# A change to a kernel

A Trainium2 kernel in Tile for eight cores. Each change is traced through the code before it is run; then its result is given, and at the end why.

## The inputs

From the reference program:

~~~python
D_MODEL = 2048
BATCH = 1
SEQ = 256
DEPTH = 2
N_META = 16
ATTN_HEADS = 16
ATTN_HEAD_DIM = 64
ATTN_WIDTH = ATTN_HEADS * ATTN_HEAD_DIM
Q_BLOCK = 128
CONV_WIDTH = D_MODEL - ATTN_WIDTH
CONV_K = 3
PROJ_WIDTH = 3 * ATTN_WIDTH + ATTN_HEADS + 3 * CONV_WIDTH
S5_GROUP = 16
S5_GROUPS = D_MODEL // S5_GROUP
S5_STATE = 64
S5_MIN_DECAY = 1e-4
S5_DT_MIN = 1e-3
S5_DT_MAX = 1e-1
FFN_HIDDEN = int(math.ceil(8 * D_MODEL / 3 / 256) * 256)
NORM_EPS = 1e-6
N_EVEN = (DEPTH + 1) // 2
N_ODD = DEPTH // 2
kernel_name = "fox_shortconv_s5_hybrid_trunk"
~~~

The reference program's inputs, by name, type and shape, before any split over the cores:

~~~text
x: bfloat16 [1, 256, 2048]
meta_tokens: bfloat16 [16, 2048]
norm_g: bfloat16 [2, 4, 2048]
ab_w_in: bfloat16 [1, 2048, 6160]
ab_b_f: bfloat16 [1, 16]
ab_conv_w: bfloat16 [1, 3, 1024]
ab_conv_b: bfloat16 [1, 1024]
ab_w_o: bfloat16 [1, 2048, 2048]
s5_a_re: bfloat16 [1, 128, 64]
s5_a_im: bfloat16 [1, 128, 64]
s5_log_step: bfloat16 [1, 128]
s5_b_re: bfloat16 [1, 128, 64, 16]
s5_b_im: bfloat16 [1, 128, 64, 16]
s5_c_re: bfloat16 [1, 128, 16, 64]
s5_c_im: bfloat16 [1, 128, 16, 64]
s5_d: bfloat16 [1, 2048]
s5_w_glu1: bfloat16 [1, 2048, 2048]
s5_w_glu2: bfloat16 [1, 2048, 2048]
ffn_w_gate: bfloat16 [2, 2048, 5632]
ffn_w_up: bfloat16 [2, 2048, 5632]
ffn_w_down: bfloat16 [2, 5632, 2048]
~~~

## The kernel

This version passes the check below. Parts that the changes do not touch are left out, as marked.

~~~python
import numpy as np
from concourse import mybir, bass
from concourse.masks import make_identity
AF = mybir.ActivationFunctionType
ALU = mybir.AluOpType
AX = mybir.AxisListType
BF = mybir.dt.bfloat16
F32 = mybir.dt.float32
AXES = ("core_a", "core_b", "hbm")
L = 272
LR = 256
NCH = 34
LNEXP = "natural_log_exp_and_others"
EPS = 1e-6
def input_shard_spec():
    ax = AXES
    return {
        "ab_b_f": (None, ax),
        "ab_conv_w": (None, None, ax),
        "ab_conv_b": (None, ax),
        "ab_w_o": (None, None, ax),
        "s5_a_re": (None, ax, None),
# ... lines 23 to 30 left out
        "s5_w_glu2": (None, None, ax),
        "ffn_w_gate": (None, None, ax),
        "ffn_w_up": (None, None, ax),
        "ffn_w_down": (None, None, ax),
    }
def _consts():
    c = np.zeros((128, 266 + 44), np.float32)
    p = np.arange(128)
    c[:, 0:128] = np.where(p[None, :] <= p[:, None], 0.0, -1e30)
    for g in range(8):
        c[:, 128 + g] = (p // 16 == g)
    for a in range(2):
        c[:, 136 + a] = (p // 64 == a)
    c[:, 138:266] = ((p[:, None] % 32) // 16 == p[None, :] // 64)
    for a in range(2):
        c[:, 308 + a] = ((p % 32) // 16 == a)
    c[:, 266:275] = np.arange(9)
    c[:, 275:308] = 8.0 * np.arange(1, 34)
    e = np.zeros((24, 3, 128), np.float32)
    for i in range(3):
        e[i::3, i] = 1.0 / 2048.0
    return c, e
def kernel(tc, ins, outs):
    nc = tc.nc
    V, S, P, T, SY = nc.vector, nc.scalar, nc.gpsimd, nc.tensor, nc.sync
    GROUP = [list(range(8))]
    out = outs[0]
    def tt(eng, o, a, b, op):
        return eng.tensor_tensor(out=o, in0=a, in1=b, op=op)
    def mul(eng, o, a, b):
        return tt(eng, o, a, b, ALU.mult)
    def add(eng, o, a, b):
        return tt(eng, o, a, b, ALU.add)
    def sub(eng, o, a, b):
        return tt(eng, o, a, b, ALU.subtract)
    def ts(eng, o, a, s1, op0, s2=None, op1=None):
        if op1 is None:
            return eng.tensor_scalar(out=o, in0=a, scalar1=s1, scalar2=None, op0=op0)
        return eng.tensor_scalar(out=o, in0=a, scalar1=s1, scalar2=s2, op0=op0, op1=op1)
    def stt(o, a, s, b, op0, op1, **kw):
        return V.scalar_tensor_tensor(out=o, in0=a, scalar=s, in1=b, op0=op0, op1=op1, **kw)
    def act(o, a, f, **kw):
        return S.activation(out=o, in_=a, func=f, **kw)
    import contextlib
    stack = contextlib.ExitStack()
    with stack:
        cp = stack.enter_context(tc.sbuf_pool(name="const", bufs=1))
# ... lines 78 to 81 left out
        def big(tag, name, shape, dt=BF):
            return ap_.tile(shape, dt, name=name, tag="big" + tag, bufs=1)
        def f2(name, shape=None, dt=F32):
            return ap_.tile(shape or [128, 2, L], dt, name=name, tag="f2", bufs=5)
        def f1(name, shape=None, dt=F32):
            return ap_.tile(shape or [128, L], dt, name=name, tag="f1", bufs=13)
        def hb(name, shape=None, dt=BF):
            return ap_.tile(shape or [128, L], dt, name=name, tag="hb", bufs=8)
        def c1(name, shape, dt=F32):
            return ap_.tile(shape, dt, name=name, tag="c1", bufs=6)
        pp = stack.enter_context(tc.psum_pool(name="ps", bufs=1))
        def acc(name, dt=F32):
            return pp.tile([128, 512 if dt == F32 else 1024], dt, name=name, tag="acc", bufs=6)
        def msc(name, dt=F32):
            return pp.tile([128, 512 if dt == F32 else 1024], dt, name=name, tag="ms", bufs=2)
        stack.enter_context(tc.manual_schedule())
        wj = cp.tile([128, 512], BF, name="wj")
        def warm(n, bank=None):
            ps = (bank or msc)("warm")
            for _ in range(n):
                T.matmul(ps[:, :], lhsT=wj[:, 0:128], rhs=wj[:, :], start=True, stop=True)
        V.memset(wj[:], 0.0)
        pid = nc.partition_id()
        chain = []
        after = []
        SYNC = mybir.DependencyInfo(mybir.DependencyClass.Sync, mybir.DependencyReason.DATA)
        def ld(out, in_, w=4):
            i = SY.dma_start(out=out, in_=in_)
            while after:
                tc.add_manual_dep(i.ins, after.pop().ins.name, SYNC, reason="loads after a send")
            if len(chain) >= w:
                tc.add_manual_dep(i.ins, chain[-w].ins.name, SYNC, reason="bounded loads")
            chain.append(i)
        x01 = big("A", "x01", [128, 2, 2048])
        u0 = big("C", "u0", [128, 16, L])
        xj = big("B", "xj", [128, 2, 2048])
        xt = [x01[:, 0, :], x01[:, 1, :]]
        x2g = xj[:, 0, 0:256]
        junk = xj[:, 1, :]
        x = ins["x"][0]
        glt = cp.tile([128, 128], BF, name="glt")
        SY.dma_start(out=xt[0][0:16, :], in_=ins["meta_tokens"][:, :])
        SY.dma_start(out=xt[0][16:128, :], in_=x[0:112, :])
        SY.dma_start(out=glt[:], in_=ins["norm_g"].rearrange("l n (k p) -> (l n k) p", p=128))
        SY.dma_start(out=xt[1][:, :], in_=x[112:240, :])
        SY.dma_start(out=x2g, in_=x[240:256, :].rearrange("t (g f) -> g t f", g=8))
        carr, earr = _consts()
        ctab = nc.inline_tensor(carr)
        etab = nc.inline_tensor(earr)
        cst = cp.tile([128, carr.shape[1]], F32, name="cst")
        selst = cp.tile([24, 3, 128], F32, name="selst")
        maskg = cst[:, 128:136]
        padm = cst[:, 136:138]
        maskw = cst[:, 138:266]
        nvec = cst[:, 266:308]
        mwc = cst[:, 308:310]
        wi = ins["ab_w_in"][0].rearrange("(k p) c -> p k c", p=128)
        wfg = cp.tile([128, 16, 2], BF, name="wfg")
        w8 = [dp.tile([128, 16, 256], BF, name=f"win{i}", offset=8192 * i) for i in range(3)]
        colb = {"q": 0, "k": 1024, "v": 2048, "gc": 3072 + 16 + 1024, "xc": 3072 + 16 + 2048, "gb": 3072 + 16}
        slot = {"q": (0, 0), "k": (0, 1), "v": (1, 0), "gc": (1, 1), "xc": (2, 0), "gb": (2, 1)}
        def load_in(n):
            i, h = slot[n]
            SY.dma_start(out=w8[i][:, :, h * 128:(h + 1) * 128], in_=wi[:, :, bass.ds(pid * 128 + colb[n], 128)])
        SY.dma_start(out=wfg[:], in_=wi[:, :, bass.ds(pid * 2 + 3072, 2)])
        load_in("q")
        bfc = cp.tile([2, 1], BF, name="bfc")
        SY.dma_start(out=bfc[:], in_=ins["ab_b_f"].rearrange("o h -> h o"))
        s5ab = cp.tile([16, 128], BF, name="s5ab")
        SY.dma_start(out=s5ab[0:8, :], in_=ins["s5_a_re"][0].rearrange("(q r) p -> q (r p)", r=2))
        SY.dma_start(out=s5ab[8:16, :], in_=ins["s5_a_im"][0].rearrange("(q r) p -> q (r p)", r=2))
        lsb = cp.tile([128, 8], BF, name="lsb")
        lsv = ins["s5_log_step"].rearrange("o (q r) -> r o q", r=2)
        for r in range(2):
            SY.dma_start(out=lsb[64 * r:64 * r + 64, :], in_=lsv[r].broadcast_to([64, 8]))
        load_in("k")
        SY.dma_start(out=cst[:], in_=ctab[:, :])
        SY.dma_start(out=selst[:], in_=etab[:, :, :])
        load_in("v")
        load_in("gc")
        cwc = cp.tile([128, 4], BF, name="cwc")
        SY.dma_start(out=cwc[:, 0:3], in_=ins["ab_conv_w"][0].rearrange("j c -> c j"))
        SY.dma_start(out=cwc[:, 3:4], in_=ins["ab_conv_b"].rearrange("o c -> c o"))
        load_in("xc")
        xo = ap_.tile([128, 3, 256], BF, name="xo", tag="KB", bufs=1)
        oc = bass.ds(pid * 256, 256)
        wo = big("A", "wo", [128, 16, 256])
        wov = ins["ab_w_o"][0].rearrange("(k p) c -> p k c", p=128)
        bw = cp.tile([128, 2, 8, 16], BF, name="bw")
        cw_in = cp.tile([128, 2, 2, 64], BF, name="cw_in")
        dcol = cp.tile([128, 2], BF, name="dcol")
        g13b = cp.tile([128, 256], BF, name="g13b")
        small = [(xo[0:16, 0], ins["meta_tokens"][:, oc]), (xo[16:128, 0], x[0:112, oc]),
                 (xo[:, 1], x[112:240, oc]), (xo[0:16, 2], x[240:256, oc])]
        for ri, n in enumerate(("s5_b_re", "s5_b_im")):
            bv = ins[n][0].rearrange("(q r) p h -> r p q h", r=2)
            small += [(bw[64 * r:64 * r + 64, ri], bv[r]) for r in range(2)]
        for ri, n in enumerate(("s5_c_re", "s5_c_im")):
            small.append((cw_in[:, ri], ins[n][0].rearrange("(t g) h p -> (g h) t p", t=2)))
        small.append((dcol[:], ins["s5_d"][0].rearrange("(t p) -> p t", p=128)))
        for o_, i_ in small[:4]:
            SY.dma_start(out=o_, in_=i_)
        load_in("gb")
        for o_, i_ in small[4:]:
            SY.dma_start(out=o_, in_=i_)
        for h in range(4):
            ld(out=wo[:, 4 * h:4 * h + 4], in_=wov[:, 4 * h:4 * h + 4])
        class FfnW:
            def __init__(self, l):
                self.l = l
                self.wgu = wp.tile([128, 16, 1408], BF, name=f"wgu{l}", tag="wgu")
                self.gv = ins["ffn_w_gate"][l].rearrange("(k p) c -> p k c", p=128)
                self.uv = ins["ffn_w_up"][l].rearrange("(k p) c -> p k c", p=128)
            def hidden(self, *groups, ks=(0, 4, 8, 12), w=4):
                wgu, gv, uv = self.wgu, self.gv, self.uv
                for c0, c1_ in groups:
                    for k in ks:
                        ld(out=wgu[:, k:k + 4, c0:c1_], in_=gv[:, k:k + 4, c0:c1_], w=w)
                        ce = min(c1_, 640)
                        ld(out=wgu[:, k:k + 4, 768 + c0:768 + ce], in_=uv[:, k:k + 4, c0:ce], w=w)
            def down(self):
                l = self.l
                ld(out=self.wgu[:, :, 704:768], in_=self.uv[:, :, 640:704])
                if l == 1:
                    ld(out=g13b[:], in_=ins["norm_g"][1, 3:4, bass.ds(pid * 256, 256)].broadcast_to([128, 256]))
                wd = self.wd = dp.tile([128, 44, 256], BF, name=f"wd{l}", offset=0)
                dv = ins["ffn_w_down"][l].rearrange("(r c) n -> c r n", r=8)
                for t in range(5):
                    for r in (0, 4):
                        ld(out=wd[:, 8 * t + r:8 * t + r + 4, :], in_=dv[128 * t:128 * t + 128, r:r + 4])
                for r in range(8):
                    ld(out=wd[16 * r:16 * r + 16, 40:44, :],
                       in_=ins["ffn_w_down"][l, 704 * r + 640:704 * r + 704].rearrange("(a p) n -> p a n", a=4), w=8)
        G0, G1, G2 = (0, 256), (256, 512), (512, 704)
        F0 = FfnW(0)
        F0.hidden(G0, ks=(0,), w=2)
        identb = cp.tile([128, 128], BF, name="identb")
        make_identity(nc, identb[:])
        identf = cp.tile([128, 128], F32, name="identf")
        P.tensor_copy(out=identf[:], in_=identb[:])
        onesf = cp.tile([128, 128], F32, name="onesf")
        V.memset(onesf[:], 1.0)
        maskb = cp.tile([128, 128], BF, name="maskb")
        invd = cp.tile([8, 128], F32, name="invd")
        V.memset(invd[:], 1.0 / 2048.0)
        onesb = cp.tile([128, 1], BF, name="onesb")
        V.memset(onesb[:], 1.0)
        e3 = cp.tile([128, 3, 3], BF, name="e3")
# ... lines 230 to 232 left out
        epsc = cp.tile([128, 1], F32, name="epsc")
        V.memset(epsc[:], EPS)
        ones1 = f1("ones1", [2, L])
        V.memset(ones1[:], 1.0)
        hpi = cp.tile([128, 1], F32, name="hpi")
        V.memset(hpi[:], float(np.pi / 2))
        sel = cp.tile([66, 2, 128], BF, name="sel")
        negc3 = hb("negc3", [66, L])
        P.memset(negc3[:], 0.0)
        P.memset(sel[:], 0.0)
        for h in range(2):
            for b in (0, 32, 64):
                P.tensor_copy(out=sel[b:b + 2, h, :], in_=identf[b:b + 2, b + h:b + h + 1].to_broadcast([2, 128]))
        zc = f1("zc", [128, L + 2])
        P.memset(zc[:, 0:2], 0.0)
        S.preload_act_table_set(LNEXP)
        t8 = lambda n: cp.tile([128, 8], F32, name=n)
        MAGIC = 12582912.0
        P1, P2 = 6.28125, 0.0019350051879882812
        P3 = float(2 * np.pi - P1 - P2)
        def s5_a():
            abp = msc("abp", BF)
            T.transpose(abp[:, 0:16], s5ab[:], identb[0:16, 0:16])
            ab = cp.tile([128, 2, 8], F32, name="ab")
            S.copy(out=ab[:].rearrange("p a b -> p (a b)"), in_=abp[:, 0:16])
            lam = t8("lam")
            ts(P, lam[:], ab[:, 0], -1e-4, ALU.min)
            dl = t8("dl")
            act(dl[:], lsb[:], AF.Exp)
            x1, ang = t8("x1"), t8("ang")
            mul(P, x1[:], lam[:], dl[:])
            mul(P, ang[:], ab[:, 1], dl[:])
            kq, rg = t8("kq"), t8("rg")
            ts(P, kq[:], ang[:], float(1.0 / (2 * np.pi)), ALU.mult)
            ts(P, kq[:], kq[:], MAGIC, ALU.add)
            ts(P, kq[:], kq[:], -MAGIC, ALU.add)
            for c in (P1, P2, P3):
                ts(P, rg[:], kq[:], -c, ALU.mult)
                add(P, ang[:], ang[:], rg[:])
            ts(P, ang[:], ang[:], 3.1415925, ALU.min, -3.1415925, ALU.max)
            mn = cp.tile([128, 9, 8], F32, name="mn")
            mul(P, mn[:], nvec[:, 0:9].unsqueeze(2).to_broadcast([128, 9, 8]), x1[:].unsqueeze(1).to_broadcast([128, 9, 8]))
            return ab, lam, x1, ang, mn
        def s5_t(ab, lam, x1, ang, mn):
            at = cp.tile([128, 42, 8], F32, name="at")
            kt = f2("kt", [128, 42, 8])
            mul(P, at[:], nvec.unsqueeze(2).to_broadcast([128, 42, 8]), ang[:].unsqueeze(1).to_broadcast([128, 42, 8]))
            ts(P, kt[:], at[:], float(1.0 / (2 * np.pi)), ALU.mult)
            ts(P, kt[:], kt[:], MAGIC, ALU.add)
            ts(P, kt[:], kt[:], -MAGIC, ALU.add)
            kw = f2("kw", [128, 42, 8])
            for c in (P1, P2, P3):
                ts(P, kw[:], kt[:], -c, ALU.mult)
                add(P, at[:], at[:], kw[:])
            ts(P, at[:], at[:], 3.1415925, ALU.min, -3.1415925, ALU.max)
            return ab, lam, x1, mn, at
        def s5_sin(ab, lam, x1, mn, at):
            tab = cp.tile([128, 2, 42, 8], F32, name="tab")
            sh = t8("sh")
            S.preload_act_table_set("silu_and_others")
            th = t8("th")
            act(th[:], x1[:], AF.Tanh, scale=0.5)
            act(tab[:, 1], at[:], AF.Sin)
            act(sh[:], at[:, 1], AF.Sin, scale=0.5)
            act(at[:], at[:], AF.Abs)
            act(tab[:, 0], at[:], AF.Sin, scale=-1.0, bias=hpi[:])
            S.preload_act_table_set(LNEXP)
            return ab, lam, th, mn, tab, sh
        def s5_small(ab, lam, th, mn, tab, sh):
            pw = cp.tile([128, 2, 9, 8], F32, name="pw")
# ... lines 303 to 306 left out
            em, td = t8("em"), t8("td")
            ts(V, td[:], th[:], -1.0, ALU.mult, 1.0, ALU.add)
            V.reciprocal(out=td[:], in_=td[:])
            stt(em[:], th[:], 2.0, td[:], ALU.mult, ALU.mult)
            stt(cm1[:], sh[:], -2.0, sh[:], ALU.mult, ALU.mult)
            mul(V, nr[:], em[:], tab[:, 0, 1])
            mul(V, den[:], lam[:], lam[:])
# ... lines 314 to 325 left out
            bb = cp.tile([128, 2, 8, 16], F32, name="bb")
            tb = cp.tile([128, 2, 8, 16], F32, name="tb")
            crb = cr[:].unsqueeze(2).to_broadcast([128, 8, 16])
            cib = ci[:].unsqueeze(2).to_broadcast([128, 8, 16])
            mul(V, bb[:, 0], bw[:, 0], crb)
            mul(V, tb[:, 0], bw[:, 1], cib)
# ... lines 332 to 335 left out
            MD = cp.tile([128, 2, 2, 4, 33], F32, name="MD")
            for t in range(2):
                V.tensor_copy(out=MD[:, t], in_=mn[:, 8, 4 * t:4 * t + 4].unsqueeze(1).unsqueeze(3).to_broadcast([128, 2, 4, 33]))
                V.memset(MD[:, t, :, :, 0:1], 0.0)
            RT = tab[:, :, 9:42, :].rearrange("p r c q -> p r q c")
            return bb, pw, RT, MD
        def s5_ct():
            CT = cp.tile([128, 2, 8, 16], F32, name="CT")
            cps = msc("cps", BF)
            for ri in range(2):
                for tt_ in range(2):
                    T.transpose(cps[0:64, (ri * 2 + tt_) * 128:(ri * 2 + tt_ + 1) * 128], cw_in[:, ri, tt_, :], identb[:])
            cpv = cps[0:64, 0:512].rearrange("p (a q r h) -> p a q r h", a=2, q=8, r=2)
            for r in range(2):
                for ri in range(2):
                    S.copy(out=CT[64 * r:64 * r + 64, ri], in_=cpv[:, ri, :, r, :])
            return CT
        ssx = cp.tile([128, 3], F32, name="ssx")
        m16 = cp.tile([128, 16], F32, name="m16")
        V.tensor_reduce(out=m16[:], in_=identf[:].rearrange("p (g t) -> p t g", g=8), axis=AX.X, op=ALU.add)
        for i in range(2):
            act(junk[:], xt[i][:], AF.Square, accum_out=ssx[:, i:i + 1])
        act(junk[:, 0:256], x2g, AF.Square, accum_out=ssx[:, 2:3])
        warm(14)
        G = cp.tile([128, 8, 16], F32, name="G")
        Go = cp.tile([128, 8, 2], F32, name="Go")
        gps = msc("gps", BF)
        T.transpose(gps[:, 0:128], glt[:], identb[:])
        V.tensor_copy(out=G[:].rearrange("p a b -> p (a b)"), in_=gps[:, 0:128])
        xg2 = big("D", "xg2", [128, 16, L])
        r0p = msc("r0p")
        r0b = f1("r0b")
        r0s = f1("r0s")
        for kk in range(0, 16, 4):
            tp = acc("tp", BF)
            tv = tp[:].rearrange("p (j t) -> p j t", j=4)
            for j in range(4):
                for i in range(2):
                    T.transpose(tv[:, j, i * 128:i * 128 + 128], xt[i][:, (kk + j) * 128:(kk + j + 1) * 128], identb[:])
            if kk < 12:
                warm(2)
            else:
                for i, n, dg in dgs:
                    T.matmul(r0p[:, i * 128:i * 128 + n], lhsT=onesf[:], rhs=dg[:, :n], start=True, stop=True)
                lnx = f1("lnx")
                act(lnx[:], r0p[:, 0:L], AF.Ln, scale=1.0 / 2048.0, bias=epsc[:])
                act(r0b[:], lnx[:], AF.Exp, scale=-0.5)
                act(r0s[:], lnx[:], AF.Exp, scale=-1.0)
            for j in range(4):
                ts(V, u0[:, kk + j, 0:256], tv[:, j, :], G[:, 0, kk + j:kk + j + 1], ALU.mult)
            if kk == 8:
                dgs = []
                for i, n, mk in ((0, 128, identf), (1, 128, identf), (2, 16, m16)):
                    dg = f1("dg", [128, 128])
                    ts(V, dg[:, :n], mk[:, :n], ssx[:, i:i + 1], ALU.mult)
                    dgs.append((i, n, dg))
                s5a = s5_a()
                s5t = s5_t(*s5a)
            if kk == 4:
                tx = msc("tx", BF)
                for h in range(2):
                    T.transpose(tx[:, 128 * h:128 * h + 128], x2g[:, 128 * h:128 * h + 128], identb[:])
                for gi, dst in ((0, u0), (2, xg2)):
                    for h in range(2):
                        gv = G[:, gi].rearrange("p (g h) -> p h g", h=2)[:, h].unsqueeze(2).to_broadcast([128, 8, 16])
                        mul(V, dst[:, :, 256:272].rearrange("p (g h) t -> p h g t", h=2)[:, h],
                            tx[:, 128 * h:128 * h + 128].rearrange("p (g t) -> p g t", g=8), gv)
            for j in range(4):
                act(xg2[:, kk + j, 0:256], tv[:, j, :], AF.Copy, scale=G[:, 2, kk + j:kk + j + 1])
        fps = msc("fps")
        for k in range(16):
            T.matmul(fps[:2, 0:L], lhsT=wfg[:, k, :], rhs=u0[:, k, :], start=(k == 0), stop=(k == 15))
        V.tensor_copy(out=maskb[:], in_=cst[:, 0:128])
        V.tensor_copy(out=Go[:], in_=G[:, :, bass.ds(pid * 2, 2)])
        bff = cp.tile([2, 1], F32, name="bff")
        V.tensor_copy(out=bff[:], in_=bfc[:])
        def proj(w, c0, m, name):
            ps = acc(name)
            for k in range(16):
                T.matmul(ps[:m, 0:L], lhsT=w[:, k, c0:c0 + m], rhs=u0[:, k, :], start=(k == 0), stop=(k == 15))
            return ps
        def wsl(n):
            i, h = slot[n]
            return w8[i], h * 128
        qT = hb("qT")
        kT = hb("kT")
        vT = hb("vT")
        zf = f1("zf", [2, L])
        mul(V, zf[:], fps[0:2, 0:L], r0b[0:2, :])
        az = f1("az", [2, L])
        act(az[:], zf[:], AF.Abs, bias=bff[:])
        act(az[:], az[:], AF.Exp, scale=-1.0)
        act(az[:], az[:], AF.Ln, bias=1.0)
        act(s5a[4][:], s5a[4][:], AF.Exp)
        mnz = f1("mnz", [2, L])
        ts(V, mnz[:], zf[:], bff[:], ALU.add, 0.0, ALU.min)
        qps = proj(*wsl("q"), 128, "qps")
        sub(V, mnz[:], az[:], mnz[:])
        negc = f1("negc", [2, L])
        V.tensor_tensor_scan(out=negc[:], data0=ones1[:], data1=mnz[:], initial=0.0, op0=ALU.mult, op1=ALU.add)
        stt(qT[:], qps[:, 0:L], 0.125, r0b[:], ALU.mult, ALU.mult)
        ps = proj(*wsl("k"), 128, "kps")
        mul(V, kT[:], ps[:, 0:L], r0b[:])
        nmid = hb("nmid", [2, L])
        V.tensor_copy(out=negc3[0:2, :], in_=negc[:])
        sub(V, mnz[:], negc[:], negc3[0:2, :])
        V.tensor_copy(out=nmid[:], in_=mnz[:])
        S.copy(out=negc3[32:34, :], in_=nmid[:])
        sub(V, negc3[64:66, :], mnz[:], nmid[:])
        vps = proj(*wsl("v"), 128, "vps")
        mul(V, vT[:], vps[:, 0:L], r0b[:])
        xown = f1("xown", [128, 2, L], BF)
        gg = cp.tile([128, 2, 2], F32, name="gg")
        mul(V, gg[:, 0, :], Go[:, 1, :], Go[:, 2, :])
        gm = cp.tile([128, 2, 2], F32, name="gm")
        V.tensor_copy(out=gm[:, 0, :], in_=Go[:, 1, :])
        ts(V, gm[:, 1, :], Go[:, 5, :], 0.5, ALU.mult)
        mul(V, gg[:, 1, :], gm[:, 1, :], Go[:, 6, :])
        QT = ((0, 128), (128, 128), (256, 16))
        sps = [acc("sps0"), acc("sps1"), acc("sps2a"), acc("sps2b")]
        def sview(qt, hh):
            q0, qn = QT[qt]
            kn = q0 + qn
            return sps[2 + hh][:qn, 0:kn] if qt == 2 else sps[hh][:qn, q0:q0 + kn]
        def qk(qt, hh):
            q0, qn = QT[qt]
            b0 = 64 * hh
            T.matmul(sview(qt, hh), lhsT=qT[b0:b0 + 64, q0:q0 + qn], rhs=kT[b0:b0 + 64, 0:q0 + qn], start=True, stop=False)
        def bias(qt, hh):
            q0, qn = QT[qt]
            sv = sview(qt, hh)
            T.matmul(sv[:, q0:q0 + qn], lhsT=identb[:qn, :qn], rhs=maskb[:qn, :qn], start=False, stop=False)
            T.matmul(sv, lhsT=sel[:, hh, 0:qn], rhs=negc3[:, 0:q0 + qn], start=False, stop=True)
        QORD = (1, 2, 0)
        for qt in QORD[:2]:
            for hh in range(2):
                qk(qt, hh)
        for qt in QORD[:2]:
            for hh in range(2):
                bias(qt, hh)
        for hh in range(2):
            qk(0, hh)
            bias(0, hh)
        vtp = msc("vtp", BF)
        for i, n in ((0, 128), (1, 128), (2, 16)):
            T.transpose(vtp[:n, i * 128:(i + 1) * 128], vT[:, i * 128:i * 128 + n], identb[:])
        gcp = proj(*wsl("gc"), 128, "gcps")
        pes = {}
        for qt in QORD:
            q0, qn = QT[qt]
            kn = q0 + qn
            nm = c1("nm", [128, 2])
            sm = c1("sm", [128, 2])
            pe = ap_.tile([128, 2, L], BF, name=f"pe{qt}", tag="f1", bufs=13)
            for hh in range(2):
                V.tensor_reduce(out=nm[:qn, hh:hh + 1], in_=sview(qt, hh), axis=AX.X, op=ALU.max, negate=True)
            for hh in range(2):
                act(pe[:qn, hh, :kn], sview(qt, hh), AF.Exp, bias=nm[:qn, hh:hh + 1], accum_out=sm[:qn, hh:hh + 1])
            pes[qt] = (pe, sm)
        vtok = ap_.tile([128, 3, 128], BF, name="vtok")
        S.copy(out=vtok[:, 0:2, :].rearrange("p a b -> p (a b)"), in_=vtp[:, 0:256])
        S.copy(out=vtok[0:16, 2, :], in_=vtp[0:16, 256:384])
        for qt in QORD:
            pe, sm = pes[qt]
            qn = QT[qt][1]
            kn = sum(QT[qt])
            V.reciprocal(out=sm[:qn], in_=sm[:qn])
            for hh in range(2):
                ts(V, pe[:qn, hh, :kn], pe[:qn, hh, :kn], sm[:qn, hh:hh + 1], ALU.mult)
        gcs = f1("gcs")
        mul(V, gcs[:], gcp[:, 0:L], r0s[:])
        cwf = cp.tile([128, 4], F32, name="cwf")
        V.tensor_copy(out=cwf[:], in_=cwc[:])
        pT = ap_.tile([128, 2, 3, L], BF, name="pT", tag="GD", bufs=1)
        for qt in QORD:
            q0, qn = QT[qt]
            kn = q0 + qn
            pe = pes[qt][0]
            tps = msc("tps", BF)
            tv = tps[:, 0:2 * (qt + 1) * qn].rearrange("p (h b q) -> p h b q", h=2, b=qt + 1)
            for hh in range(2):
                for kb in range(qt + 1):
                    kbn = min(128, kn - kb * 128)
                    T.transpose(tv[:kbn, hh, kb, :], pe[:qn, hh, kb * 128:kb * 128 + kbn], identb[:qn, :qn])
            nb = min(qt + 1, 2)
            V.tensor_copy(out=pT[:, :, 0:nb, q0:kn], in_=tv[:, :, 0:nb, :])
            if qt == 2:
                V.tensor_copy(out=pT[:16, :, 2, q0:kn], in_=tv[:16, :, 2, :])
        xcp = proj(*wsl("xc"), 128, "xcps")
        oT = hb("oT")
        ops = acc("ops")
        for hh in range(2):
            b0 = 64 * hh
            for kb, (k0, kbn) in enumerate(QT):
                T.matmul(ops[b0:b0 + 64, k0:L], lhsT=vtok[:kbn, kb, b0:b0 + 64], rhs=pT[:kbn, hh, kb, k0:L],
                         start=(kb == 0), stop=(kb == 2), skip_group_check=True)
        s5s = s5_sin(*s5t)
        mul(V, zc[:, 2:], xcp[:, 0:L], gcs[:])
        cv = f1("cv")
        ts(V, cv[:], zc[:, 0:L], cwf[:, 0:1], ALU.mult, cwf[:, 3:4], ALU.add)
        V.tensor_copy(out=oT[:], in_=ops[:, 0:L])
        stt(cv[:], zc[:, 1:L + 1], cwf[:, 1:2], cv[:], ALU.mult, ALU.add)
        stt(cv[:], zc[:, 2:L + 2], cwf[:, 2:3], cv[:], ALU.mult, ALU.add)
        mul(V, cv[:], cv[:], r0b[:])
        ps = proj(*wsl("gb"), 128, "gbps")
        cT = hb("cT")
        mul(V, cT[:], ps[:, 0:L], cv[:])
        agA = ap_.tile([128, 16, L], BF, name="agA")
        agM = ap_.tile([128, 8, 2, L], BF, name="agM")
        agH0 = hp.tile([128, 44, L], BF, name="agH0", offset=0)
        agS = [ap_.tile([24, L], F32, name=f"agS{i}") for i in range(5)]
        agF = ap_.tile([128, 2, 8], F32, name="agF")
        def fl3(a):
            return a.rearrange("p a b c -> p a (b c)")
        r5i = []
        lnl = []
        def rstd_from(ps_ap, n, name, hcopy=None):
            r = f1(name)
            ln = f1("ln")
            lnl[:] = [ln]
            r5i[:] = [act(ln[:, 0:n], ps_ap, AF.Ln, bias=epsc[:])]
            if hcopy is not None:
                act(hcopy[:, 0:n], ln[:, 0:n], AF.Exp, scale=-0.5)
            act(r[:, 0:n], ln[:, 0:n], AF.Exp, scale=-0.5)
            return r
        def colsum(srcs, n, name):
            st = pp.tile([1, 512], F32, name=name, tag="ms", bufs=2)
            for i, s in enumerate(srcs):
                T.matmul(st[0:1, 0:n], lhsT=onesb[:], rhs=s, start=(i == 0), stop=(i == len(srcs) - 1))
            sb = f1("stsb", [1, L])
            S.copy(out=sb[0:1, 0:n], in_=st[0:1, 0:n])
            return sb
        def bcast_sum(ag, n, name):
            ps = pp.tile([128, 512], F32, name=name, tag="ms", bufs=2)
            T.matmul(ps[:, 0:n], lhsT=invd[:], rhs=ag[0:8, 0:n], start=True, stop=True)
            return ps
        def ag_send(cc, dst, src, sem, pat, **sizes):
            return cc.remote_dma_broadcast_einops(dst, src, remote_sem=sem, repeat=pat, sizes=sizes or None)
        def mixer_out(cc, sems, mps, n, base, agm, agsA, gi, base_u, hown, pre, loads, extra=None, mk_mgg=None):
            mgg = f1(pre + "mgg", [128, 2, L], BF)
            mg = f2(pre + "mg")
            msq = f1(pre + "msq", [128, 2, L], BF)
            hf = 0.5 if mk_mgg else 1.0
            for t in range(2):
                if mk_mgg:
                    mk_mgg(t)
                    act(msq[:, t, 0:n], mps[t], AF.Square, scale=hf)
                elif t == 1:
                    act(msq[:, t, 0:n], mps[t], AF.Square)
                ts(V, mgg[:, t, 0:n], mps[t], gg[:, gi, t:t + 1], ALU.mult)
                if t == 0 and not mk_mgg:
                    act(msq[:, t, 0:n], mps[t], AF.Square)
# ... lines 588 to 591 left out
            for t in range(2):
                mgi = act(mg[:, t, 0:n], mps[t], AF.Copy, scale=gm[:, gi, t:t + 1])
            after.append(mgi)
            loads()
            if mk_mgg:
                S.preload_act_table_set(LNEXP)
            warm(8)
            if extra:
                extra()
# ... lines 601 to 607 left out
            for t in range(2):
                mul(P, h1[:, t, 0:n], mg[:, t, 0:n], r1[:, 0:n])
                add(P, h1[:, t, 0:n], h1[:, t, 0:n], hown[:, t])
            u2 = big("C" if gi == 0 else "D", pre + "u2", [128, 16, L])
            u2v = u2[:, :, 0:n].rearrange("p (r t) f -> p r t f", t=2)
            for t, ra, re in ((0, 0, 2), (0, 2, 5), (0, 5, 8), (1, 0, 4), (1, 4, 8)):
                rb = r1h[:, 0:n].unsqueeze(1).to_broadcast([128, re - ra, n])
                mul(V, u2v[:, ra:re, t, :], agm[:, ra:re, t, 0:n], rb)
                add(V, u2v[:, ra:re, t, :], u2v[:, ra:re, t, :], base_u(ra, re, t))
# ... lines 617 to 619 left out
        def s2_send(cc, hsq, n, agsB, sem, pre):
            sb2 = colsum([hsq[:, t, 0:n] for t in range(2)], n, pre + "cs2")
            return ag_send(cc, agsB[0:8, 0:n], sb2[0:1, 0:n], sem, "R p f -> S (R p) f")
        def s2_recv(cc, i3, n, agsB, sem, pre):
            cc.wait_inc(sem, i3, acquire=[agsB[0:8, 0:n]])
            rp2 = bcast_sum(agsB, n, pre + "rp2")
            r2 = rstd_from(rp2[:, 0:n], n, "r2")
            shh = f1(pre + "shh")
            S.copy(out=shh[:, 0:n], in_=rp2[:, 0:n])
            return r2, shh
        KORD = [2 * r + t for t in range(2) for r in range(8)]
        def ffn_hidden(cc, sems, u2, st, n, wgu, agH, pre, extra=None):
            incs = []
            def mm(ps, c0, k):
                T.matmul(ps[:, 0:n], lhsT=wgu[:, k, c0:c0 + 128], rhs=u2[:, k, 0:n], start=(k == 0), stop=(k == 15))
            def finish(t, gp, up, r2):
                if t < 5:
                    m, ga, ua, rr = 128, gp[:, 0:n], up[:, 0:n], r2[:, 0:n]
                else:
                    m, ga, ua, rr = 64, gp[0:64, 0:n], gp[64:128, 0:n], r2[64:128, 0:n]
                g1 = f1("g1")
# ... lines 641 to 646 left out
                if t < 5:
                    dst = agH[:, 8 * t:8 * t + 8, 0:n]
                    incs.append((ag_send(cc, dst, hd[:, 0:n], sems[t], "R p f -> S p R f"), dst))
                else:
                    dst = agH[:, 40:44, 0:n]
                    incs.append((ag_send(cc, dst, hd[:64, 0:n], sems[t], "R (a p) f -> S (R p) a f", a=4), dst))
            warm(6)
            head = [(acc(pre + "g"), acc(pre + "u")) for _ in range(2)]
            hsq, agsB, s2s = st
            for ki, k in enumerate(KORD):
                if ki == 5:
                    i3 = s2_send(cc, hsq, n, agsB, s2s, pre)
# ... lines 659 to 663 left out
            for t in range(2, 6):
                gp = acc(pre + "g")
                up = acc(pre + "u") if t < 5 else None
                for k in KORD:
                    mm(gp, 128 * t, k)
# ... lines 669 to 679 left out
            S.preload_act_table_set(LNEXP)
            for t, (i, d) in enumerate(incs):
                cc.wait_inc(sems[t], i, acquire=[d])
            return r2, shh
        def s5_big(bb, pw, CT, res):
            WT = big("B", "WT", [128, 2, 2, 8, 4, 2, 16])
            GD = ap_.tile([128, 2, 9, 8, 16], BF, name="GD", tag="GD", bufs=1)
            def pwh(r, n, h):
                return pw[:, r, 0:n, 4 * h:4 * h + 4].unsqueeze(3).to_broadcast([128, n, 4, 16])
            def vh(a, r, n, h):
                return a[:, r, 4 * h:4 * h + 4].unsqueeze(1).to_broadcast([128, n, 4, 16])
            E = V
            bbp = cp.tile([128, 2, 8, 32], BF, name="bbp")
            for r in range(2):
                ts(E, bbp[:, :, :, 16 * r:16 * r + 16], bb[:], padm[:, r:r + 1], ALU.mult)
            for src, n, dst in ((bb, 8, WT), (CT, 9, GD)):
                for ri in range(2):
                    for h in range(2):
# ... lines 698 to 701 left out
                        mul(E, tb2[:, 0:n], pwh(1, n, h), vh(src, 1 - ri, n, h))
                        if dst is WT:
                            wa, wb = [a[:, 0:n].rearrange("p n q h -> p (n q) h").unsqueeze(2).to_broadcast([128, 32, 2, 16]) for a in (ta, tb2)]
                            tt(E, WT[:, ri, h].rearrange("p n q r h -> p (n q) r h"), wa, wb, ALU.add if ri else ALU.subtract)
                        elif ri == 0:
                            sub(E, dst[:, ri, :, hs, :], ta[:, 0:n], tb2[:, 0:n])
                        else:
                            stt(fl3(dst[:, ri, :, hs, :]), fl3(ta[:, 0:n]), -1.0, fl3(tb2[:, 0:n]), ALU.mult, ALU.subtract)
                        yield
            CW = big("A", "CW", [128, 2, 8, 8, 32])
# ... lines 712 to 715 left out
            WTT = big("D", "WTT", [128, 2, 2, 8, 128])
# ... lines 717 to 726 left out
            KB = ap_.tile([128, 2, 8, 8, 16], BF, name="KB", tag="KB", bufs=1)
# ... lines 728 to 744 left out
        with tc.collective(replica_groups=GROUP, shared_outs=outsA, sems=5) as cc:
# ... lines 746 to 754 left out
            CT = s5_ct()
# ... lines 756 to 758 left out
            def own_and_tables():
                gens.append(s5_big(bb, pw, CT, s5res))
                step(1)
            def step(n=1):
                for _ in range(n):
                    next(gens[0], None)
# ... lines 765 to 774 left out
            def loads0():
                F0.hidden(G1, G2)
                F0.down()
            def base0(ra, re, t):
                return xg2[:].rearrange("p (r t) f -> p r t f", t=2)[:, ra:re, t, :]
            u2, h1, hsq = mixer_out(cc, sm_[2:5], [mp[t][:, 0:L] for t in range(2)], L, None, agM, agS[0], 0, base0, xown[:], "a", loads0,
                                    own_and_tables)
        with tc.collective(replica_groups=GROUP, shared_outs=[agH0[:], agS[1][:], agS[2][:]], sems=8) as cc:
# ... lines 783 to 797 left out
            CW, WTT, KB = s5res
# ... lines 799 to 805 left out
            st3 = pp.tile([3, 512], F32, name="st3", tag="ms", bufs=2)
# ... lines 807 to 822 left out
            for n in ("s5_w_glu1", "s5_w_glu2"):
                glu.append(hp.tile([128, 16, 256], BF, name=n, offset=8192 * len(glu)))
# ... lines 825 to 877 left out
        for t, E in ((0, V), (1, P)):
# ... lines 879 to 927 left out
        def mgg1(t):
            stt(m1[:, t, :], sgs[t][:], 1.0, zp[0][t][:, 0:LR], ALU.add, ALU.mult)
        def base1(ra, re, t):
            return agR[:, ra:re, t, :]
# ... lines 932 to 934 left out
        agH1 = hp.tile([128, 44, LR], BF, name="agH1", offset=0)
        with tc.collective(replica_groups=GROUP, shared_outs=[agH1[:], agS[4][:], agR[:]], sems=8) as cc:
# ... lines 937 to 940 left out
            ih = []
            def h3_tokens(n_):
                calls.append(n_)
                if len(calls) == 2:
                    V.tensor_copy(out=h3b[:], in_=h3[:, :, 0:LR])
                if len(calls) == 3:
                    h3p = msc("h3p", BF)
                    for tt_ in range(2):
                        for t in range(2):
                            T.transpose(h3p[:, tt_ * 256 + t * 128: tt_ * 256 + (t + 1) * 128], h3b[:, t, tt_ * 128:(tt_ + 1) * 128], identb[:])
                    S.copy(out=h3t[:].rearrange("p a b -> p (a b)"), in_=h3p[:, 0:512])
                    ih.append(ag_send(cc, agR[:], h3t[:], sm_[7], "R p t f -> S p R t f"))
# ... lines 953 to 963 left out
        with tc.collective(replica_groups=GROUP, shared_outs=[agA[:], agM[:], agF[:]], sems=4) as cc:
            sm_ = cc.sems
            ssf = cp.tile([128, 2], F32, name="ssf")
            rsF = cp.tile([128, 2], F32, name="rsF")
# ... lines 968 to 975 left out
            j8 = cp.tile([128, 2, 8], F32, name="j8")
            def rstd(t):
                rt = rsF[:, t:t + 1]
                cc.wait_inc(sm_[t], i1[t], acquire=[agF[:, t, :]])
                act(j8[:, t], agF[:, t, :], AF.Copy, accum_out=rt)
                act(rt, rt, AF.Ln, scale=1.0 / 2048.0, bias=epsc[:])
                act(rt, rt, AF.Exp, scale=-0.5)
                cc.wait_inc(sm_[2 + t], io[t], acquire=[agO[t]])
            def scaled(t, a):
                act(ofin[:, t, a:a + 2], agO[t][:, a:a + 2], AF.Copy, scale=rsF[:, t:t + 1])
            def full(t):
                stt(ofin[:, t, 0:4], agO[t][:, 0:4], rsF[:, t:t + 1], agR[:, 0:4, t, :], ALU.mult, ALU.add)
                SY.dma_start(out=out[0, 128 * t:128 * t + 128, 0:1024], in_=ofin[:, t, 0:4].rearrange("p r f -> p (r f)"))
            def plus(E, t, a):
                add(E, ofin[:, t, a:a + 2], ofin[:, t, a:a + 2], agR[:, a:a + 2, t, :])
            def store(t):
                SY.dma_start(out=out[0, 128 * t:128 * t + 128, 1024:2048], in_=ofin[:, t, 4:8].rearrange("p r f -> p (r f)"))
# ... lines 993 to 1007 left out
~~~

## The check

Each version is built for the chip and then run in the instruction-level simulator with its race detector on. The run must end, and the outputs must be finite and agree with the reference within bounds. A version can fail by a data race, a semaphore race, a deadlock, NaN or inf, wrong values, a read of memory that it has not written, or a refusal by the build. The simulator fills memory that was never written with NaN and refuses most reads of bytes that still belong to an earlier tile. Tile gives a tile its slot at its first write; tiles of one tag take their slots in the order in which the code first writes them, while other ready work may be reordered; a deadlock over slots is found when the kernel is built.

## Change 1, to the kernel above

~~~diff
--- before.py
+++ after.py
@@ -43,9 +43,9 @@
         c[:, 136 + a] = (p // 64 == a)
     c[:, 138:266] = ((p[:, None] % 32) // 16 == p[None, :] // 64)
     for a in range(2):
-        c[:, 308 + a] = ((p % 32) // 16 == a)
-    c[:, 266:275] = np.arange(9)
-    c[:, 275:308] = 8.0 * np.arange(1, 34)
+        c[:, 266 + a] = ((p % 32) // 16 == a)
+    c[:, 268:277] = np.arange(9)
+    c[:, 277:310] = 8.0 * np.arange(1, 34)
     e = np.zeros((24, 3, 128), np.float32)
     for i in range(3):
         e[i::3, i] = 1.0 / 2048.0
@@ -133,8 +133,8 @@
         maskg = cst[:, 128:136]
         padm = cst[:, 136:138]
         maskw = cst[:, 138:266]
-        nvec = cst[:, 266:308]
-        mwc = cst[:, 308:310]
+        nvec = cst[:, 268:310]
+        mwc = cst[:, 266:268]
         wi = ins["ab_w_in"][0].rearrange("(k p) c -> p k c", p=128)
         wfg = cp.tile([128, 16, 2], BF, name="wfg")
         w8 = [dp.tile([128, 16, 256], BF, name=f"win{i}", offset=8192 * i) for i in range(3)]
@@ -143,10 +143,6 @@
         def load_in(n):
             i, h = slot[n]
             SY.dma_start(out=w8[i][:, :, h * 128:(h + 1) * 128], in_=wi[:, :, bass.ds(pid * 128 + colb[n], 128)])
-        SY.dma_start(out=wfg[:], in_=wi[:, :, bass.ds(pid * 2 + 3072, 2)])
-        load_in("q")
-        bfc = cp.tile([2, 1], BF, name="bfc")
-        SY.dma_start(out=bfc[:], in_=ins["ab_b_f"].rearrange("o h -> h o"))
         s5ab = cp.tile([16, 128], BF, name="s5ab")
         SY.dma_start(out=s5ab[0:8, :], in_=ins["s5_a_re"][0].rearrange("(q r) p -> q (r p)", r=2))
         SY.dma_start(out=s5ab[8:16, :], in_=ins["s5_a_im"][0].rearrange("(q r) p -> q (r p)", r=2))
@@ -154,11 +150,16 @@
         lsv = ins["s5_log_step"].rearrange("o (q r) -> r o q", r=2)
         for r in range(2):
             SY.dma_start(out=lsb[64 * r:64 * r + 64, :], in_=lsv[r].broadcast_to([64, 8]))
+        SY.dma_start(out=nvec, in_=ctab[:, 268:310])
+        SY.dma_start(out=wfg[:], in_=wi[:, :, bass.ds(pid * 2 + 3072, 2)])
+        load_in("q")
+        bfc = cp.tile([2, 1], BF, name="bfc")
+        SY.dma_start(out=bfc[:], in_=ins["ab_b_f"].rearrange("o h -> h o"))
         load_in("k")
-        SY.dma_start(out=cst[:], in_=ctab[:, :])
-        SY.dma_start(out=selst[:], in_=etab[:, :, :])
+        SY.dma_start(out=cst[:, 0:268], in_=ctab[:, 0:268])
         load_in("v")
         load_in("gc")
+        SY.dma_start(out=selst[:], in_=etab[:, :, :])
         cwc = cp.tile([128, 4], BF, name="cwc")
         SY.dma_start(out=cwc[:, 0:3], in_=ins["ab_conv_w"][0].rearrange("j c -> c j"))
         SY.dma_start(out=cwc[:, 3:4], in_=ins["ab_conv_b"].rearrange("o c -> c o"))
@@ -366,46 +367,62 @@
         r0p = msc("r0p")
         r0b = f1("r0b")
         r0s = f1("r0s")
-        for kk in range(0, 16, 4):
+        tvs = []
+        def x_tiles(kk):
             tp = acc("tp", BF)
             tv = tp[:].rearrange("p (j t) -> p j t", j=4)
             for j in range(4):
                 for i in range(2):
                     T.transpose(tv[:, j, i * 128:i * 128 + 128], xt[i][:, (kk + j) * 128:(kk + j + 1) * 128], identb[:])
-            if kk < 12:
-                warm(2)
-            else:
+            tvs.append(tv)
+        def to_u0(E, kk):
+            for j in range(4):
+                if E is V:
+                    ts(V, u0[:, kk + j, 0:256], tvs[kk // 4][:, j, :], G[:, 0, kk + j:kk + j + 1], ALU.mult)
+                else:
+                    act(u0[:, kk + j, 0:256], tvs[kk // 4][:, j, :], AF.Copy, scale=G[:, 0, kk + j:kk + j + 1])
+        def to_xg2(E, kk, js=range(4)):
+            for j in js:
+                if E is V:
+                    ts(V, xg2[:, kk + j, 0:256], tvs[kk // 4][:, j, :], G[:, 2, kk + j:kk + j + 1], ALU.mult)
+                else:
+                    act(xg2[:, kk + j, 0:256], tvs[kk // 4][:, j, :], AF.Copy, scale=G[:, 2, kk + j:kk + j + 1])
+        def last_rows(gi, dst):
+            for h in range(2):
+                gv = G[:, gi].rearrange("p (g h) -> p h g", h=2)[:, h].unsqueeze(2).to_broadcast([128, 8, 16])
+                mul(V, dst[:, :, 256:272].rearrange("p (g h) t -> p h g t", h=2)[:, h],
+                    tx[:, 128 * h:128 * h + 128].rearrange("p (g t) -> p g t", g=8), gv)
+        x_tiles(0)
+        tx = msc("tx", BF)
+        for h in range(2):
+            T.transpose(tx[:, 128 * h:128 * h + 128], x2g[:, 128 * h:128 * h + 128], identb[:])
+        for kk in (4, 8, 12):
+            x_tiles(kk)
+        warm(2)
+        to_u0(V, 0)
+        last_rows(0, u0)
+        to_u0(V, 4)
+        dgs = []
+        for i, n, mk in ((0, 128, identf), (1, 128, identf), (2, 16, m16)):
+            dg = f1("dg", [128, 128])
+            ts(V, dg[:, :n], mk[:, :n], ssx[:, i:i + 1], ALU.mult)
+            dgs.append((i, n, dg))
+        to_u0(V, 8)
+        to_u0(S, 12)
+        last_rows(2, xg2)
+        s5a = s5_a()
+        s5t = s5_t(*s5a)
+        fps = msc("fps")
+        for n_, k in enumerate((0, 1, 2, 3, 4, 5, 6, 7, 12, 13, 14, 15, 8, 9, 10, 11)):
+            if n_ == 4:
                 for i, n, dg in dgs:
                     T.matmul(r0p[:, i * 128:i * 128 + n], lhsT=onesf[:], rhs=dg[:, :n], start=True, stop=True)
-                lnx = f1("lnx")
-                act(lnx[:], r0p[:, 0:L], AF.Ln, scale=1.0 / 2048.0, bias=epsc[:])
-                act(r0b[:], lnx[:], AF.Exp, scale=-0.5)
-                act(r0s[:], lnx[:], AF.Exp, scale=-1.0)
-            for j in range(4):
-                ts(V, u0[:, kk + j, 0:256], tv[:, j, :], G[:, 0, kk + j:kk + j + 1], ALU.mult)
-            if kk == 8:
-                dgs = []
-                for i, n, mk in ((0, 128, identf), (1, 128, identf), (2, 16, m16)):
-                    dg = f1("dg", [128, 128])
-                    ts(V, dg[:, :n], mk[:, :n], ssx[:, i:i + 1], ALU.mult)
-                    dgs.append((i, n, dg))
-                s5a = s5_a()
-                s5t = s5_t(*s5a)
-            if kk == 4:
-                tx = msc("tx", BF)
-                for h in range(2):
-                    T.transpose(tx[:, 128 * h:128 * h + 128], x2g[:, 128 * h:128 * h + 128], identb[:])
-                for gi, dst in ((0, u0), (2, xg2)):
-                    for h in range(2):
-                        gv = G[:, gi].rearrange("p (g h) -> p h g", h=2)[:, h].unsqueeze(2).to_broadcast([128, 8, 16])
-                        mul(V, dst[:, :, 256:272].rearrange("p (g h) t -> p h g t", h=2)[:, h],
-                            tx[:, 128 * h:128 * h + 128].rearrange("p (g t) -> p g t", g=8), gv)
-            for j in range(4):
-                act(xg2[:, kk + j, 0:256], tv[:, j, :], AF.Copy, scale=G[:, 2, kk + j:kk + j + 1])
-        fps = msc("fps")
-        for k in range(16):
-            T.matmul(fps[:2, 0:L], lhsT=wfg[:, k, :], rhs=u0[:, k, :], start=(k == 0), stop=(k == 15))
-        V.tensor_copy(out=maskb[:], in_=cst[:, 0:128])
+            T.matmul(fps[:2, 0:L], lhsT=wfg[:, k, :], rhs=u0[:, k, :], start=(n_ == 0), stop=(n_ == 15))
+        lnx = f1("lnx")
+        act(lnx[:], r0p[:, 0:L], AF.Ln, scale=1.0 / 2048.0, bias=epsc[:])
+        act(r0b[:], lnx[:], AF.Exp, scale=-0.5)
+        act(r0s[:], lnx[:], AF.Exp, scale=-1.0)
+        to_xg2(S, 0, (0, 1))
         V.tensor_copy(out=Go[:], in_=G[:, :, bass.ds(pid * 2, 2)])
         bff = cp.tile([2, 1], F32, name="bff")
         V.tensor_copy(out=bff[:], in_=bfc[:])
@@ -429,6 +446,10 @@
         act(s5a[4][:], s5a[4][:], AF.Exp)
         mnz = f1("mnz", [2, L])
         ts(V, mnz[:], zf[:], bff[:], ALU.add, 0.0, ALU.min)
+        to_xg2(S, 0, (2, 3))
+        to_xg2(S, 4)
+        to_xg2(V, 8)
+        to_xg2(V, 12)
         qps = proj(*wsl("q"), 128, "qps")
         sub(V, mnz[:], az[:], mnz[:])
         negc = f1("negc", [2, L])
@@ -442,8 +463,7 @@
         V.tensor_copy(out=nmid[:], in_=mnz[:])
         S.copy(out=negc3[32:34, :], in_=nmid[:])
         sub(V, negc3[64:66, :], mnz[:], nmid[:])
-        vps = proj(*wsl("v"), 128, "vps")
-        mul(V, vT[:], vps[:, 0:L], r0b[:])
+        V.tensor_copy(out=maskb[:], in_=cst[:, 0:128])
         xown = f1("xown", [128, 2, L], BF)
         gg = cp.tile([128, 2, 2], F32, name="gg")
         mul(V, gg[:, 0, :], Go[:, 1, :], Go[:, 2, :])
@@ -476,10 +496,11 @@
         for hh in range(2):
             qk(0, hh)
             bias(0, hh)
+        vps = proj(*wsl("v"), 128, "vps")
+        gcp = proj(*wsl("gc"), 128, "gcps")
         vtp = msc("vtp", BF)
         for i, n in ((0, 128), (1, 128), (2, 16)):
             T.transpose(vtp[:n, i * 128:(i + 1) * 128], vT[:, i * 128:i * 128 + n], identb[:])
-        gcp = proj(*wsl("gc"), 128, "gcps")
         pes = {}
         for qt in QORD:
             q0, qn = QT[qt]
@@ -492,6 +513,7 @@
             for hh in range(2):
                 act(pe[:qn, hh, :kn], sview(qt, hh), AF.Exp, bias=nm[:qn, hh:hh + 1], accum_out=sm[:qn, hh:hh + 1])
             pes[qt] = (pe, sm)
+        mul(V, vT[:], vps[:, 0:L], r0b[:])
         vtok = ap_.tile([128, 3, 128], BF, name="vtok")
         S.copy(out=vtok[:, 0:2, :].rearrange("p a b -> p (a b)"), in_=vtp[:, 0:256])
         S.copy(out=vtok[0:16, 2, :], in_=vtp[0:16, 256:384])
~~~

### Trace

1. Hunks, in order.
 - `_consts`: the two-column mask moves to 266:268, `np.arange(9)` to 268:277, the multiples of 8 to 277:310.
 - Views: `nvec = cst[:, 268:310]`, `mwc = cst[:, 266:268]`.
 - Loads: `wfg`, `q` and `bfc` move after `s5ab` and `lsb`; `cst` is filled by two DMAs (268:310, then 0:268); `selst` moves after `gc`.
 - The x loop is split into `x_tiles`, `to_u0`, `to_xg2` and `last_rows`; tags `acc`, `ms` and `f1`; buffers `u0`, `xg2`, `r0p` and `fps`; a new k order.
 - `to_xg2` calls land around `mnz`; eight of the sixteen `xg2` columns go to V.
 - `vps` and its multiply leave the place after `negc3`; the `maskb` copy takes it.
 - `vps` and `gcp` are projected before the `vtp` transposes.
 - `mul(V, vT[:], vps[:, 0:L], r0b[:])` goes after the softmax loop.

2. Constants. The array has 266 + 44 = 310 columns. 268:277 holds 9 values and 277:310 holds 33, so `nvec` has 42 columns, as `[128, 42, 8]` requires. `nvec[:, 0:9]` is still 0..8, and `tab[:, :, 9:42, :]` still takes the 33 multiples. `mwc` has its two columns at 266:268. The views and the table agree.

3. Split load of `cst`. Does every read have a writer? 268:310 comes from `SY.dma_start(out=nvec, in_=ctab[:, 268:310])`, and 0:268 from `cst[:, 0:268]`. Together they cover 310 columns without overlap. `s5_a` reads `nvec`, `maskb` reads 0:128, and both reads stand later in the code than their loads. The destinations are SBUF and the issuer is SY, which is legal. Closed by these two DMA lines.

4. Moved loads. `wfg`, `w8[0]` and `bfc` are still written before the first `fps` matmul and before `bff` is copied. `selst` is still ahead of the `wo` loads. `wo` shares tag `bigA` with `x01`, so it waits for the release of `x01`; every load that the x section needs precedes it on SY, hence no cycle appears through that wait.

5. Slots of tag `acc` (6). First writes: tp0, tp4, tp8 and tp12 take slots 0 to 3, `qps` 4, `kps` 5. `sps0`, `sps1`, `sps2a` and `sps2b` then need slots 0 to 3, which are released after the last `to_xg2`. All four `to_xg2` groups stand before `qps` in the code and depend only on `tvs` and `G`. `vps` takes the slot of `qps` after the `stt` into `qT`, and `gcp` that of `kps` after `mul(V, kT...)`. Six tiles are live, six slots exist. No cycle here.

6. Slots of tag `ms` (2). Order of first writes: the `warm(14)` bank, `gps`, `tx`, the `warm(2)` bank, `abp`, `fps`, `r0p`. `gps` is released by the copy into `G`. `abp` can take the bank of `warm(2)`, since only matmuls touch that. `fps` takes the bank of `tx` once `last_rows(2, xg2)` has read it; that call precedes `s5_a()`. `r0p` is first written at `n_ == 4`, when `abp` has been read by `S.copy`. Could `r0p` hold a bank from its early `msc("r0p")`? No, the slot comes at the first write. Closed.

7. Do the `r0p` matmuls inside the open `fps` group disturb it? `start=True` clears bits over one bank and the quadrants written, as the Trainium skill's PSUM page states; `r0p` and `fps` are two live tiles in two banks. The three `r0p` writes cover columns 0:128, 128:256 and 256:272, all completed with `start=True` and never accumulated onto, so clearing the bits costs nothing. Closed.

8. k order of `fps`: 0..7, 12..15, 8..11. That is 16 distinct values; `n_ == 0` starts, `n_ == 15` stops. `u0` columns 0:256 for k 0..3, 4..7 and 8..11 come from V, 12..15 from S, and columns 256:272 for all k from `last_rows(0, u0)`. All stand before the first `fps` matmul.

9. `xg2`. Column groups 0 and 4 come from S, 8 and 12 from V; group 0 is split as (0, 1) and (2, 3). First trip writes k = 0, 1, last trip k = 12..15; rows 256:272 come from `last_rows(2, xg2)`. All sixteen are covered before `base0` can read them. PSUM reads by V and S are legal, with one PSUM tensor input each. The same PSUM tile is read by V for `u0` and S for `xg2`; Tile serializes same-bank accesses of different engines.

10. `maskb`. Its copy now stands after the write to `negc3[64:66, :]` and before `bias` uses it as `rhs`. Written before read; closed.

11. `vT`. Who writes it before its first read? `vT = hb("vT")` only declares it. In the new order: `vps = proj(*wsl("v"), 128, "vps")`, then `gcp = ...`, then `vtp = msc("vtp", BF)` and three trips of `T.transpose(vtp[:n, i * 128:(i + 1) * 128], vT[:, i * 128:i * 128 + n], identb[:])`. The trips read `vT` columns 0:128, 128:256 and 256:272. The sole write, `mul(V, vT[:], vps[:, 0:L], r0b[:])`, comes after the whole `pes` loop.

12. Could dependency tracking put the write first? Dependencies come from the access history in the order of the code. At the transposes the history of `vT` has no write, so there is no read-after-write edge; the later multiply gets at most a write-after-read edge, which holds it behind the transposes. Reordering of ready work cannot turn that round. Moreover, a slot is given at the first write, so at the read `vT` has no slot of its own: its bytes are unwritten, or still another `hb` tile's. The removed line `mul(V, vT[:], ...)` after the old `vps` was what served this read.

13. Does anything else fill `vT`? The lines between `vT = hb("vT")` and the transposes write `qT`, `kT`, `nmid` and `negc3`, which are other tiles. `vtok` copies from `vtp`, so the bad values would enter the `ops` matmuls as well. The finding does not depend on a left-out line, since the span between declaration and read is printed in full.

14. Weighing. Constants, loads, slots, the `fps` order and `xg2` coverage close. The transposes that read `vT` before its sole write are certain on every schedule. NaN downstream would follow only if that read were let through, and a stall at build over the slotless tile is a lesser possibility. The forecast is a read of memory that was never written.

Verdict before the run: it reads memory that it has not written, or goes out of bounds (chance of passing: 3 in 100).

### Result

The version produced NaN or inf.

~~~text
concourse.bass_interp.WorkerFailure: Worker process crashed during simulation: 1 (exit code 1), 2 (exit code 1), 3 (exit code 1), 4 (exit code 1), 5 (exit code 1), 6 (exit code 1), 7 (exit code 1), 8 (exit code 1)
Worker 1 raised bass_rust.NonfiniteError: vtp_525 has 32768 nan elements, 100%
(The other workers' errors are in this exception's `raised`, and on stderr.)
~~~

## Trying a fix

Step 11 found the missing write of `vT`. `vtp_525` is its transpose; 32768 is 128 by 256, the part `vtp[:, 0:256]` copied into `vtok`. The transposes must follow the multiply; moving them there keeps the softmax reductions ahead of it on V and TensorE's order unchanged.

~~~diff
--- before.py
+++ after.py
@@ -499,7 +499,4 @@
         vps = proj(*wsl("v"), 128, "vps")
         gcp = proj(*wsl("gc"), 128, "gcps")
-        vtp = msc("vtp", BF)
-        for i, n in ((0, 128), (1, 128), (2, 16)):
-            T.transpose(vtp[:n, i * 128:(i + 1) * 128], vT[:, i * 128:i * 128 + n], identb[:])
         pes = {}
         for qt in QORD:
@@ -515,4 +512,7 @@
             pes[qt] = (pe, sm)
         mul(V, vT[:], vps[:, 0:L], r0b[:])
+        vtp = msc("vtp", BF)
+        for i, n in ((0, 128), (1, 128), (2, 16)):
+            T.transpose(vtp[:n, i * 128:(i + 1) * 128], vT[:, i * 128:i * 128 + n], identb[:])
         vtok = ap_.tile([128, 3, 128], BF, name="vtok")
         S.copy(out=vtok[:, 0:2, :].rearrange("p a b -> p (a b)"), in_=vtp[:, 0:256])
~~~

The multiply now precedes the three transposes in the code, so Tile gives them a read-after-write wait, and `vtok` copies finite values. The softmax loop issues nothing on TensorE and takes no `ms` slot, so neither that queue nor the two-slot order changes. `vT` gets its `hb` slot after `nmid`, within eight. A left-out line could still hide a second fault from the larger reordering, but the printed slots and reads close. Chance of passing: 90 in 100.

The patched version passed the check.

The run confirms that, with the transposes placed after the write of `vT`, the version passes the check (the patched version was not run on a chip). The patch cures the fault and keeps every reordering of the change except the early place of the `vtp` transposes, which now wait for the reductions ahead of the multiply on V. Moving the multiply up before `vtp` (not run) would by the same rule also put the write before the reads, but ahead of those reductions.

## Why change 1 failed

The rule is that Tile takes dependencies from the access history in code order, so a write that stands after a read can only be held behind it. Before the change, `mul(V, vT[:], vps[:, 0:L], r0b[:])` right after the `vps` projection, ahead of the transposes, protected them.

On a chip (not run) the transposes would read whatever those SBUF bytes held, and `vtok` would carry it into the `ops` matmuls in place of v, so the attention output would be wrong there too. This follows from the printed dataflow.

The trace in hindsight. Step 11 decided it: it places the sole write after the `pes` loop, and step 12 shows that no edge can reverse the two. Step 9's pairing of V for `u0` with S for `xg2` on one PSUM tile holds only for groups 0 and 4, since V reads group 8 for both and group 12 has S for `u0` and V for `xg2`; this did not bear on the fault.

Step 12 left open unwritten bytes or another tile's bytes; the 100% NaN points to unwritten ones. Step 14's doubts are settled: the build did not stall, and the read was let through, so the failure showed as NaN in `vtp` and not as the unwritten read that the verdict named. The trace named no second fault, and the patched version shows none.

To carry over. When a projection and its scaling multiply are moved apart to reorder engine work, find every reader of the multiply's output and check that each still follows that multiply in the code. A tile declared earlier is not thereby written.
